# A change to a kernel

A Trainium2 kernel in raw Bass. Each change is traced through the code before it is run; then its result is given, and at the end why.

## The inputs

From the reference program:

~~~python
D_MODEL = 1024
BATCH = 1
SEQ = 128
DEPTH = 1
DEC_BATCH = 1
DEC_SEQ = 512
PAST_LEN = 128
GRID_W = 64
CHUNK = 128
GMLP_WIDTH = 1024
GMLP_GROUPS = 8
GMLP_GROUP_DIM = GMLP_WIDTH // GMLP_GROUPS
SSD_INNER = 2 * D_MODEL
SSD_HEADDIM = 64
SSD_HEADS = SSD_INNER // SSD_HEADDIM
SSD_GROUPS = 4
SSD_HPG = SSD_HEADS // SSD_GROUPS
SSD_STATE = 128
SSD_CONV = 5
SSD_CONV_CH = SSD_INNER + 2 * SSD_GROUPS * SSD_STATE
N_EXPERTS = 16
N_EXPERT_GROUPS = 4
EXPERTS_PER_GROUP = N_EXPERTS // N_EXPERT_GROUPS
TOP_K = 2
D_EXPERT = 512
N_MOD = 6
EPS = 1e-6
IN_PROJ_DIM = 2 * D_MODEL + 2 * GMLP_WIDTH + SSD_INNER + SSD_CONV_CH + 2 * SSD_HEADS
IN_SPLITS = (
    D_MODEL,
    2 * D_MODEL,
    2 * D_MODEL + GMLP_WIDTH,
    2 * D_MODEL + 2 * GMLP_WIDTH,
    2 * D_MODEL + 2 * GMLP_WIDTH + SSD_INNER,
    2 * D_MODEL + 2 * GMLP_WIDTH + SSD_INNER + SSD_CONV_CH,
    2 * D_MODEL + 2 * GMLP_WIDTH + SSD_INNER + SSD_CONV_CH + SSD_HEADS,
)
~~~

The reference program's inputs, by name, type and shape:

~~~text
x_prompt: float32 [1, 128, 1024]
x_sample: float32 [1, 512, 1024]
state_ssd: float32 [1, 1, 2, 32, 64, 128]
c: float32 [1, 1024]
c_ctx: float32 [1024]
w_mod: float32 [1, 1024, 6144]
b_mod: float32 [1, 6144]
norm1_w: float32 [1, 1024]
w_in: float32 [1, 1024, 9280]
gmlp_norm_w: float32 [1, 1024]
gmlp_ws: float32 [1, 8, 128, 128]
gmlp_bs: float32 [1, 8, 128]
conv_w: float32 [1, 5, 3072]
conv_b: float32 [1, 3072]
dt_bias: float32 [1, 2, 32]
a_log: float32 [1, 2, 32]
d_skip: float32 [1, 32]
ssd_norm_w: float32 [1, 2048]
w_branch_a: float32 [1, 1024, 1024]
w_branch_b: float32 [1, 2048, 1024]
w_out: float32 [1, 1024, 1024]
norm2_w: float32 [1, 1024]
router_w: float32 [1024, 16]
router_bias: float32 [16]
w_gate_e: float32 [1, 16, 1024, 512]
w_up_e: float32 [1, 16, 1024, 512]
w_down_e: float32 [1, 16, 512, 1024]
final_norm_w: float32 [1024]
~~~

## The kernel

This version passes the check below. Parts that the changes do not touch are left out, as marked.

~~~python
import concourse.bass as bass
from concourse import mybir
from contextlib import ExitStack
F32 = mybir.dt.float32
F32R = mybir.dt.float32r
BF16 = mybir.dt.bfloat16
I32 = mybir.dt.int32
U32 = mybir.dt.uint32
ALU = mybir.AluOpType
ACT = mybir.ActivationFunctionType
AX = mybir.AxisListType
P = 128
D = 1024
KD = D // P
NC = 5
T = NC * P
LAT = T - P
HALF = T // 2
G = 4
# ... lines 20 to 22 left out
GW = HPG * HD
INNER = G * GW
KI = INNER // P
# ... lines 26 to 30 left out
UNIT = 2048
# ... lines 32 to 34 left out
O_H = 0
O_X = 10240
O_BC = 20480
O_TMP = 28160
O_MG = 33280
O_RAW = 38400
O_HL = 42496
# ... lines 42 to 45 left out
class Kit:
# ... lines 47 to 51 left out
        self.ps = ctx.enter_context(nc.psum_tensor("banks", [P, 8, 512], F32))
    def sem(self, name):
        self.sems.append(self.nc.alloc_semaphore(name=name))
        return self.sems[-1]
# ... lines 56 to 64 left out
    def at(self, off, *dims):
        n = 1
        for d in dims:
            n *= d
        first = max(o for o in REGIONS if o <= off)
        end = min(o for o in REGIONS + (ARENA,) if o >= off + n)
        t = self.placed(f"words_{first}_{end}", first, end - first, F32)
        return self.shaped(t[:, off - first:off - first + n], dims)
# ... lines 73 to 83 left out
    def const(self, name, n=P):
        return self.at(O_K, KOFF["end"])[:, KOFF[name]:KOFF[name] + n]
class Chain:
    def __init__(self, eng, sem):
        self.eng, self.sem, self.n = eng, sem, 0
# ... lines 89 to 95 left out
        self.nc, self.units, self.count, self.first = kit.nc, units, units.shape[0], 0
        self.raw = kit.at(O_RAW, 2, UNIT)
        self.hi, self.lo = kit.rnd(O_HL, 2, UNIT), kit.rnd(O_HL + 2 * UNIT, 2, UNIT)
# ... lines 99 to 109 left out
        self.nc, self.units, self.count = stream.nc, stream.units, stream.count
        self.first, self.n = stream.first, n
        self.raw, self.hi, self.lo = stream.raw, stream.hi, stream.lo
# ... lines 113 to 150 left out
        last = nc.tensor.matmul(out, lhs[1](k), rhs[0](k), start=False, stop=(k == nk - 1))
# ... lines 152 to 154 left out
        last = split3(nc, out(h), [lambda k, x=x: x[:, k, t * P:(t + 1) * P] for x in w],
                      [lambda k, x=x: x[:, k, h * HALF:(h + 1) * HALF] for x in moving], nk)
# ... lines 157 to 164 left out
def stage_modulate(kit, stream, io, scr):
    nc, ps = kit.nc, kit.ps
    WM = [kit.at(o, 4096) for o in (O_H, O_H + 5120, O_MG, O_BC + 2304)]
# ... lines 168 to 172 left out
    cond = kit.at(O_TMP, 16)
    sc = kit.at(O_TMP + 16, 16)
    row = kit.at(O_TMP + 32, 2048)
    brow = kit.at(O_TMP + 2080, 2048)
    n1 = kit.at(O_TMP + 4128, KD)
    AS = kit.at(O_TMP + 4136, 2, KD, 2)
    ssq = kit.at(O_TMP + 4168, NC)
    rr = kit.at(O_TMP + 4173, NC)
    sq = kit.at(O_BC, D)
    full = kit.at(O_BC + 1024, 2, T)
    hi, lo = kit.rnd(O_H, KD, T), kit.rnd(O_H + 5120, KD, T)
    ident = kit.const("ident")
    s_small, s_x, s_w = kit.sem("m_small"), kit.sem("m_x"), [kit.sem(f"m_w{j}") for j in range(4)]
# ... lines 186 to 188 left out
    with nc.Block() as block:
# ... lines 190 to 206 left out
        def _(act):
# ... lines 208 to 217 left out
            for k in range(KD):
# ... lines 219 to 222 left out
                for st, lo_, hi_ in ((0, 0, P), (1, P, T)):
                    b = 2 * (k % 2)
                    src = ps[:, b:b + 2, :].rearrange("p a b -> p (a b)")[:, lo_:hi_]
                    nc.scalar.activation(full[:, k % 2, lo_:hi_], src, ACT.Identity,
                                         scale=AS[:, 1, k, st:st + 1],
                                         bias=AS[:, 0, k, st:st + 1]).then_inc(s_full, 1)
# ... lines 229 to 281 left out
def stage_gmlp(kit, stream, io, scr, ht):
    nc, ps = kit.nc, kit.ps
# ... lines 284 to 289 left out
    nw = kit.at(O_TMP + 3328, KD)
    ssq = kit.at(O_TMP + 3336, NC)
    rr = kit.at(O_TMP + 3341, NC)
# ... lines 293 to 300 left out
    s_sq, s_n = kit.sem("g_squares"), kit.sem("g_norm")
    s_mix, s_m, s_split = kit.sem("g_mixed"), kit.sem("g_product"), kit.sem("g_split")
    s_zero, s_zo = kit.sem("g_zero"), kit.sem("g_zeros_stored")
    with nc.Block() as block:
# ... lines 305 to 400 left out
        def _(dve):
# ... lines 402 to 416 left out
            for g in range(KD):
# ... lines 418 to 429 left out
                nc.vector.tensor_tensor(ya_lo[:, g, :], f, ya_hi[:, g, :].bitcast(F32), ALU.subtract).then_inc(s_n, 1)
# ... lines 431 to 463 left out
def stage_conv(kit, stream, io):
    nc, ps = kit.nc, kit.ps
# ... lines 466 to 469 left out
    X, Bt = kit.at(O_X, NC, INNER), kit.at(O_BC + 5120, NC, G * P)
    BCT = kit.at(O_BC, 2 * G, T)
    ht = [kit.rnd(o, KD, T) for o in (O_H, O_H + 5120)]
    ident = kit.const("ident")
    w = stream.section(n)
    s_in, s_pad, s_t0 = kit.sem("c_in"), kit.sem("c_pad"), kit.sem("c_tile0")
    s_pre, s_cv, s_silu, s_tr, s_x = (kit.sem("c_" + x) for x in ("pre", "conv", "silu", "turned", "x"))
    turned = lambda tile: tile < 20
    dest = lambda tile: post[:, tile % 2, :] if tile < 16 else BCT[:, tile - 16, :]
    raw, whi, wlo = kit.at(O_BC, 512), kit.rnd(O_BC + 512, 512), kit.rnd(O_BC + 1024, 512)
    bias = kit.at(O_BC + 1536, 1)[0:64]
# ... lines 481 to 486 left out
    with nc.Block() as block:
        @block.sync
        def _(sp):
            sp.dma_start(raw, io["w_dt"]).then_inc(d_in, 16)
            sp.dma_start(bias, io["dt_bias"]).then_inc(d_in, 16)
            sp.dma_start(alog, io["a_log"].partition_broadcast(P)).then_inc(d_in, 16)
            sp.dma_start(cw, io["conv_w"].rearrange("p (t k) -> p t k", k=TAPS)).then_inc(s_in, 16)
            sp.dma_start(cb, io["conv_b"]).then_inc(s_in, 16)
# ... lines 495 to 497 left out
        def _(pe):
            def turn(i):
                for t in range(2):
# ... lines 501 to 503 left out
                    pe.wait_ge(s_silu, 2 * tile + 2)
# ... lines 505 to 509 left out
                    last.then_inc(s_tr, 1)
# ... lines 511 to 535 left out
        def _(act):
# ... lines 537 to 539 left out
            nc.scalar.activation(dtT.rearrange("p (h n) -> p h n", h=2), ps[0:64, 0:2, 0:HALF], ACT.Identity,
                                 bias=bias).then_inc(d_act, 1)
# ... lines 542 to 545 left out
            nc.scalar.activation(e, e, ACT.Exp, scale=-1.0).then_inc(d_act, 1)
            nc.scalar.activation(alog, alog, ACT.Exp).then_inc(d_act, 1)
            act.wait_ge(s_in, 32)
            act.wait_ge(s_pad, 3)
            def take_turned(i):
                for t in range(2):
# ... lines 552 to 554 left out
                    act.wait_ge(s_tr, tile + 1)
                    src = ps[:, 4 + 2 * t:6 + 2 * t, :].rearrange("p a b -> p (a b)")[:, 0:T].rearrange("p (c n) -> p c n", c=NC)
                    d = X[:, :, tile * P:(tile + 1) * P] if tile < 16 else Bt[:, :, (tile - 16) * P:(tile - 15) * P]
                    nc.scalar.activation(d, src, ACT.Copy).then_inc(s_x, 1)
            for i in range(n):
# ... lines 560 to 570 left out
                for t in range(2):
# ... lines 572 to 575 left out
                    for a, b, o in ((0, P, 0), (P, T, 2)):
                        nc.scalar.activation(dest(tile)[:, a:b], acc[:, t, a + o:b + o], ACT.Silu,
                                             bias=cb[:, tile:tile + 1]).then_inc(s_silu, 1)
            take_turned(n - 1)
        @block.vector
        def _(dve):
            ch = Chain(dve, d_dve)
            dve.wait_ge(d_hl, 1)
            nc.vector.tensor_tensor(wlo, raw, whi.bitcast(F32), ALU.subtract).then_inc(d_hl, 1)
# ... lines 585 to 610 left out
            dve.wait_ge(s_in, 32)
            dve.wait_ge(s_pad, 3)
            for i in range(n):
                if w.exists(i + 1):
                    w.split_lo(dve, i + 1)
                for t in range(2):
                    tile = 2 * i + t
                    dve.wait_ge(s_pre, 3 * (tile + 1))
                    if i:
                        dve.wait_ge(s_silu, 2 * (tile - 1))
                    for k in range(TAPS):
                        src, tap = pre[:, t, k:k + W0 - 4], cw[:, tile, k:k + 1]
                        if k == 0:
                            nc.vector.tensor_scalar(acc[:, t, :], src, tap, None, ALU.mult).then_inc(s_cv, 1)
# ... lines 625 to 628 left out
def stage_gates(kit, stream, io, scr):
    nc, ps = kit.nc, kit.ps
# ... lines 631 to 633 left out
    s_pe, s_silu, s_t0, s_sig = kit.sem("z_chunk"), kit.sem("z_silu"), kit.sem("z_tile0"), kit.sem("z_sigmoid")
# ... lines 635 to 638 left out
    with nc.Block() as block:
# ... lines 640 to 644 left out
        def _(pe):
            for i in range(nz):
                w.ready(pe, i)
                for c in range(NC):
                    if i:
                        pe.wait_ge(s_silu, NC * (i - 1) + c + 1)
# ... lines 651 to 654 left out
            pe.wait_ge(s_silu, NC * nz)
# ... lines 656 to 665 left out
        def _(act):
            for i in range(nz):
                w.split_hi(act, i + 1)
                for c in range(NC):
# ... lines 670 to 672 left out
                    nc.scalar.activation(zs[:, c, :], ps[:, c, 0:UC], ACT.Silu).then_inc(s_silu, 1)
# ... lines 674 to 686 left out
        def _(pool):
            for i in range(nz):
                for c in range(NC):
                    pool.wait_ge(s_silu, NC * i + c + 1)
                    pool.dma_start(scr["z"][c * P:(c + 1) * P, i * UC:(i + 1) * UC], zs[:, c, :]).then_inc(s_out[c], 16)
            for i in range(ng):
                for t in range(2):
                    pool.wait_ge(s_sig, 2 * i + t + 1)
                    pool.dma_start(scr["gb"][2 * i + t], gs[:, t, :]).then_inc(s_gout[t], 16)
            for c in range(NC):
# ... lines 697 to 703 stand in the diff
    R = kit.at(O_HL + 2048, 4, 512)
    GX, TT, M, XD = (kit.at(O_HL + 4096 + 1024 * j, 2, 512) for j in range(4))
    EX = kit.at(O_TMP, 6, NC, 32)
    DD = kit.at(O_TMP + 960, 2, NC, 32)
    CB = kit.at(O_TMP + 1280, 2, 2, P)
    OF = kit.at(O_TMP + 1792, 2, 2, 256)
    YK = kit.at(O_TMP + 2816, 2, 256)
    DSK = kit.at(O_TMP + 3328, 32)
# ... lines 712 to 717 stand in the diff
    sums = [(kit.const(m), d) for m, d in (("le", 0), ("gt", 0), ("one", 0), ("ge", 1), ("lt", 1), ("one", 1))]
    le, ge, gt, lt = (kit.const(m) for m in ("le", "ge", "gt", "lt"))
    names = ("in", "ex", "exa", "dd", "r", "seg", "g", "a1", "cbp", "cb", "t", "m", "y", "yk", "ev", "xd", "stp",
             "st", "cst")
# ... lines 722 to 727 stand in the diff
    ev = lambda j: 6 * j if j <= NL else 6 * NL + 2 * (j - NL)
    ctx_states = [(d, 0, g) for d in range(2) for g in range(G)]
    fwd = [(0, c, g) for c in (1, 2, 3) for g in range(G)]
    bwd = [(1, c, g) for c in (4, 3, 2) for g in range(G)]
    states = ctx_states + fwd + bwd
    NX, NF = len(ctx_states), len(ctx_states) + len(fwd)
    bank_of = lambda x: 7 if x >= NF or x % 2 else 6
    hb = lambda c: (hB0, hB1)[(4 - c) % 2]
    x_at = {}
    for x, (d, c, g) in enumerate(bwd):
        x_at[subs.index((c, g, 0))] = NF + x
# ... lines 739 to 747 stand in the diff
            for x, (d, c, g) in enumerate(ctx_states):
# ... lines 749 to 756 stand in the diff
                c, g, q = subs[j]
                if j >= 2:
                    pool.wait_ge(s_seg, j - 1)
                for d, mask in ((0, le), (1, ge)):
                    hs = heads4(g, q)
                    av = A[:, c, 32 * d + hs.start:32 * d + hs.stop]
                    nc.gpsimd.tensor_tensor(byhead(R[:, 2 * d + j % 2, :], 4), av.unsqueeze(2).broadcast_to([P, 4, P]),
                                            mask.unsqueeze(1).broadcast_to([P, 4, P]), ALU.mult).then_inc(s_r, 1)
            def weigh(x):
# ... lines 766 to 768 left out
                nc.gpsimd.tensor_tensor(byhead(XD[:, x % 2, :], HPG), byhead(X[:, c, cols(g)], HPG),
# ... lines 770 to 772 left out
            for x in range(NF):
# ... lines 774 to 776 left out
            pool.wait_ge(s_in, 48)
            for j, (c, g, q) in enumerate(subs):
                if j + 2 < NS:
# ... lines 780 to 784 left out
                nc.gpsimd.tensor_tensor(byhead(YK[:, j % 2, :], 4), byhead(X[:, c, g * GW + q * 256:g * GW + (q + 1) * 256], 4),
# ... lines 786 to 788 left out
        def _(pe):
            def state(x):
                d, c, g = states[x]
                pe.wait_ge(s_xd, x + 1)
                if x >= NF:
                    pe.wait_ge(s_st, x - NX)
                elif x >= NX + 2:
                    pe.wait_ge(s_st, x - NX - 1)
# ... lines 797 to 799 left out
                if x < NX:
# ... lines 801 to 806 left out
            def prepare(j):
                c, g, q = subs[j]
                pe.wait_ge(s_r, 2 * j + 2)
                if j >= 2:
                    pe.wait_ge(s_g, j - 1)
                nc.tensor.matmul(ps[:, j % 2, :], gt, R[:, j % 2, :], start=True, stop=False)
                nc.tensor.matmul(ps[:, j % 2, :], lt, R[:, 2 + j % 2, :], start=False, stop=True).then_inc(s_seg, 1)
                if q == 0:
                    gi = j // 2
                    if gi >= 2:
# ... lines 817 to 828 stand in the diff
                if j + 1 < NS:
# ... lines 830 to 835 stand in the diff
                    pe.wait_ge(s_in, 48)
                    pe.wait_ge(s_st, NF - NX)
                if c:
                    pe.wait_ge(s_st, NF - NX + 4 * (4 - c))
                    ct = CT[:, g, c * P:(c + 1) * P]
                    w4 = slice(g * GW + q * 256, g * GW + (q + 1) * 256)
                    nc.tensor.matmul(ps[:, 5 + j % 2, 0:256], ct, hF[:, c - 1, w4], start=True, stop=True)
                    nc.tensor.matmul(ps[:, 5 + j % 2, 256:512], ct, hb(c)[:, w4], start=True, stop=True)
                pe.wait_ge(s_m, j + 1)
                for h in range(4):
                    x0 = g * GW + q * 256 + (h // 2) * P
                    last = nc.tensor.matmul(ps[:, 2 + j % 2, h * P:(h + 1) * P], M[:, j % 2, h * P:(h + 1) * P],
                                            X[:, c, x0:x0 + P], start=True, stop=True)
# ... lines 849 to 854 stand in the diff
                                     ACT.Exp).then_inc(s_exa, 1)
            for x in range(NX):
                act.wait_ge(s_stp, x + 1)
                if x >= 2:
                    act.wait_ge(s_so[x % 2], 16 * (x // 2))
                nc.scalar.activation(SO[:, x % 2, :], ps[:, bank_of(x), :], ACT.Copy).then_inc(s_cst, 1)
            for j, (c, g, q) in enumerate(subs):
# ... lines 862 to 865 left out
                act.wait_ge(s_cb, 2 * (j // 2) + 2)
                for h in range(4):
                    dt = DT[:, c, g * HPG + 4 * q + h:g * HPG + 4 * q + h + 1]
                    nc.scalar.activation(TT[:, j % 2, h * P:(h + 1) * P], CB[:, (j // 2) % 2, 0, :], ACT.Copy,
                                         scale=dt).then_inc(s_a1, 1)
        @block.vector
        def _(dve):
# ... lines 873 to 876 left out
            def carry(x):
                d, c, g = states[x]
                if d == 0:
                    src, dst = hF[:, c - 1, cols(g)], hF[:, c, cols(g)]
                else:
                    src, dst = hb(c)[:, cols(g)], hb(c - 1)[:, cols(g)]
                    dve.wait_ge(s_y, 8 * (4 - c))
                dec = EX[:, 3 * d + 2, c, g * HPG:(g + 1) * HPG].unsqueeze(2).broadcast_to([P, HPG, HD])
                n = x - NX
                nc.vector.tensor_tensor(byhead(HT_[:, x % 2, :], HPG), byhead(src, HPG), dec, ALU.mult).then_inc(s_dd, 1)
# ... lines 887 to 897 stand in the diff
                if gi >= 2:
                    dve.wait_ge(s_a1, 8 * (gi - 1))
                    dve.wait_ge(s_t, 8 * (gi - 1))
                nc.vector.tensor_tensor(CB[:, gi % 2, 0, :], src, le, ALU.mult).then_inc(s_cb, 1)
                nc.vector.tensor_tensor(CB[:, gi % 2, 1, :], src, ge, ALU.mult).then_inc(s_cb, 1)
            def take_y(j):
                c, g, q = subs[j]
                w4 = slice(g * GW + q * 256, g * GW + (q + 1) * 256)
                v = ps[:, 2 + j % 2, :].rearrange("p (a n) -> p a n", a=2)
                n = ev(j)
                dve.wait_ge(s_y, j + 1)
                dve.wait_ge(s_yk, j + 1)
                dst = V1[:, j % 2, :] if c else X[:, c, w4]
# ... lines 911 to 920 left out
                if c:
# ... lines 922 to 924 left out
                    nc.vector.tensor_tensor(X[:, c, w4], dst, OF[:, j % 2, 1, :], ALU.add).then_inc(s_ev, 1)
            masks(0)
            for j, (c, g, q) in enumerate(subs):
                if j % 2 and j + 1 < NS:
                    masks((j + 1) // 2)
                dve.wait_ge(s_a1, 4 * j + 4)
                dve.wait_ge(s_cb, 2 * (j // 2) + 2)
# ... lines 932 to 934 left out
                    nc.vector.scalar_tensor_tensor(out=tt, in0=CB[:, (j // 2) % 2, 1, :], scalar=dt, in1=tt,
                                                   op0=ALU.mult, op1=ALU.add).then_inc(s_t, 1)
                dve.wait_ge(s_t, 4 * j + 4)
                dve.wait_ge(s_g, j + 1)
                if j >= 2:
                    dve.wait_ge(s_y, j - 1)
                nc.vector.tensor_tensor(M[:, j % 2, :], TT[:, j % 2, :], GX[:, j % 2, :], ALU.mult).then_inc(s_m, 1)
                if j:
                    take_y(j - 1)
                if j in x_at:
# ... lines 945 to 1075 stand in the diff
    y = [kit.rnd(o, KI, T) for o in (O_H, O_BC)]
    MG = kit.at(O_MG, KD, T)
    hi, lo = kit.rnd(O_X, KD, T), kit.rnd(O_X + 5120, KD, T)
    gate, v = kit.at(O_TMP + 2560, 2, T), kit.at(O_TMP + 3840, 2, T)
    w = stream.section(8)
    s_g = [kit.sem(f"b_gate{j}") for j in range(2)]
    s_v, s_hi, s_lo = kit.sem("b_merged"), kit.sem("b_hi"), kit.sem("b_lo")
    with nc.Block() as block:
        @block.sync
        def _(sp):
            for i in range(8):
                if i >= 2:
                    sp.wait_ge(s_v, 2 * (i - 2) + 1)
                sp.dma_start(gate[:, i % 2, :], scr["gb"][i]).then_inc(s_g[i % 2], 16)
                w.load(sp, i + 2)
        @block.tensor
        def _(pe):
            for i in range(8):
# ... lines 1094 to 1096 left out
                feature_tile(nc, w.parts(i, KI), 0, y, lambda h: halves(kit, i % 2)[:, h, :], KI).then_inc(w.used, 1)
        @block.scalar
        def _(act):
            for i in range(8):
# ... lines 1101 to 1103 left out
                nc.scalar.activation(hi[:, i, :], v[:, i % 2, :], ACT.Copy).then_inc(s_hi, 1)
        @block.vector
        def _(dve):
            for i in range(8):
# ... lines 1108 to 1114 left out
                dve.wait_ge(s_hi, i + 1)
                nc.vector.tensor_tensor(lo[:, i, :], v[:, i % 2, :], hi[:, i, :].bitcast(F32), ALU.subtract).then_inc(s_lo, 1)
                dve.wait_ge(s_lo, i + 1)
T_G2, T_FN, T_RT = O_TMP, O_TMP + 2048, O_TMP + 3072
# ... lines 1119 to 1123 left out
        self.bias = kit.at(T_RT + 64, NE)
        self.work = T_RT + 64 + NE
def stage_out(kit, stream, io, scr, ex):
    nc, ps = kit.nc, kit.ps
# ... lines 1128 to 1135 left out
    ssq, rr = kit.at(O_MG + 3712, NC), kit.at(O_MG + 3720, NC)
    score = kit.at(O_MG + 3728, NC, NE)
    ident = kit.const("ident")
    w = stream.section(4)
    (s_in, s_x, s_pe, s_x2, s_p, s_a2, s_sq, s_rt, s_ms, s_h2, s_tr, s_ht, s_rr, s_sc) = (
        kit.sem("o_" + v) for v in ("in", "x", "chunk", "x2", "product", "scale", "squares", "root", "mean", "h2",
                                    "turned", "ht", "router", "scores"))
    with nc.Block() as block:
        @block.sync
        def _(sp):
            sp.dma_start(x2, scr["xp"].rearrange("(c p) d -> p c d", p=P)).then_inc(s_x, 16)
            for q, dst in enumerate((G1, S2, A2, G2)):
                for st in range(2):
                    sp.dma_start(dst[:, st, :], scr["mod"][st:st + 1, q * D:(q + 1) * D].partition_broadcast(P)).then_inc(s_in, 16)
            sp.dma_start(N2, io["norm2"].partition_broadcast(P)).then_inc(s_in, 16)
            sp.dma_start(FN, io["fnorm"].partition_broadcast(P)).then_inc(s_in, 16)
            sp.dma_start(Routing(kit).bias, io["router_b"].partition_broadcast(P)).then_inc(s_in, 16)
            sp.dma_start(rw, io["router_w"].rearrange("p (k e) -> p k e", k=KD)).then_inc(s_in, 16)
# ... lines 1154 to 1159 left out
        def _(pe):
# ... lines 1161 to 1165 left out
            def turn(c):
# ... lines 1167 to 1171 left out
                last.then_inc(s_tr, 1)
# ... lines 1173 to 1183 left out
            pe.wait_ge(s_in, 192)
# ... lines 1185 to 1196 left out
        def _(act):
            for i in range(3):
                w.split_hi(act, i + 1)
            def take_turned(c):
                act.wait_ge(s_tr, c + 1)
# ... lines 1202 to 1205 left out
            for c in range(NC):
                act.wait_ge(s_x2, NC * 3 + c + 1)
                if c:
                    act.wait_ge(s_sq, c)
                nc.scalar.activation(sq, x2[:, c, :], ACT.Square, accum_out=ssq[:, c:c + 1]).then_inc(s_sq, 1)
                act.wait_ge(s_ms, 2 * c + 2)
                nc.scalar.activation(rr[:, c:c + 1], rr[:, c:c + 1], ACT.Sqrt).then_inc(s_rt, 1)
# ... lines 1213 to 1219 left out
        def _(dve):
            w.split_lo(dve, 1)
            dve.wait_ge(s_in, 192)
# ... lines 1223 to 1226 left out
            def norm(c):
                st = min(c, 1)
                dve.wait_ge(s_sq, c + 1)
                nc.vector.tensor_scalar(ssq[:, c:c + 1], ssq[:, c:c + 1], 1.0 / D, EPS, ALU.mult, ALU.add).then_inc(s_ms, 1)
                dve.wait_ge(s_ms, 2 * c + 1)
                nc.vector.reciprocal(rr[:, c:c + 1], ssq[:, c:c + 1]).then_inc(s_ms, 1)
# ... lines 1233 to 1254 left out
def stage_route(kit, io, scr, ex):
    nc, ps = kit.nc, kit.ps
# ... lines 1257 to 1259 left out
    at = [r.work]
# ... lines 1261 to 1284 left out
    with nc.Block() as block:
# ... lines 1286 to 1295 left out
        def _(dve):
# ... lines 1297 to 1308 left out
            do(nc.vector.tensor_copy(oneb, kit.const("one")))
# ... lines 1310 to 1342 left out
            src, dst = ext, ca
            for sh in (1, 2, 4, 8):
                do(nc.vector.tensor_copy(dst[:, 0:sh], src[:, 0:sh]))
                do(tt(dst[:, sh:NE], src[:, sh:NE], src[:, 0:NE - sh], ALU.add))
                src, dst = dst, (cb if dst is ca else ca)
# ... lines 1348 to 1360 left out
            one = lambda v: v[0:1]
# ... lines 1362 to 1400 left out
class Experts:
    def __init__(self, kit):
        self.kit, self.nc = kit, kit.nc
# ... lines 1404 to 1408 left out
        self.hi, self.lo = self.kit.rnd(O_X, 3, UNIT), self.kit.rnd(O_X + 3 * UNIT, 3, UNIT)
    def source(self, io, e, q):
        w = io[("wg", "wu", "wd")[q // 2]]
        src = w[e] if isinstance(e, int) else w[bass.ds(e, 1)].rearrange("a p d -> (a p) d")
# ... lines 1413 to 1439 left out
def stage_experts(kit, io, scr, ex):
    nc, ps = kit.nc, kit.ps
# ... lines 1442 to 1446 left out
    ident = kit.const("ident")
# ... lines 1448 to 1453 left out
    row = lambda ap: ap.rearrange("a p d -> (a p) d")
    inner = lambda eng: eng.value_load(r.table[0:1, NMB:NMB + 1], min_val=NE // 2 - 2, max_val=NMB // 2 - 2)
    expert = lambda eng, b: eng.value_load(r.table[0:1, bass.ds(b, 1)], min_val=0, max_val=NE - 1)
    after = lambda u, j: (1, j) if u == 0 else (0, j.plus(1))
    before = lambda u, j: (1, j.plus(-1)) if u == 0 else (0, j)
    count = lambda u, j, more=0: j.times(2, u + 1 + more)
    zero = Pair(None, 0)
    with nc.Block() as block:
# ... lines 1462 to 1491 left out
        def _(pool):
            n = inner(pool)
            def store(u, j):
                pool.wait_ge(y_low, count(u, j))
                pool.wait_ge(y_high, count(u, j))
                pool.dma_start(row(ys[bass.ds(j.times(2, u), 1)]), YB[:, u, :]).then_inc(y_stored[u], 16)
# ... lines 1498 to 1507 left out
        def _(pe):
# ... lines 1509 to 1520 left out
            def gate_and_up(u, j):
# ... lines 1522 to 1525 left out
                for q in range(4):
                    unit_ready(ex.through(u, j, q))
                    hi, lo = ex.hi[:, q % 3, :], ex.lo[:, q % 3, :]
# ... lines 1529 to 1542 left out
            def down(u, j, ready):
# ... lines 1544 to 1548 left out
                for q in (4, 5):
                    unit_ready(ready[q - 4])
                    hi, lo = ex.hi[:, q % 3, :], ex.lo[:, q % 3, :]
# ... lines 1552 to 1576 left out
        def _(act):
# ... lines 1578 to 1585 left out
            def silu_gate(u, j):
# ... lines 1587 to 1589 left out
                nc.scalar.activation(AB, ps[:, 2 * u, :], ACT.Silu).then_inc(silu, 1)
# ... lines 1591 to 1629 left out
        def _(dve):
# ... lines 1631 to 1633 left out
            def take_rows(u, j):
                dve.wait_ge(rows_hi, count(u, j))
                tt(HB[1].rearrange("p k n -> p (k n)"), ps[:, 6:8, :].rearrange("p a b -> p (a b)"),
                   HB[0].rearrange("p k n -> p (k n)").bitcast(F32), ALU.subtract).then_inc(rows_lo, 1)
# ... lines 1638 to 1640 left out
            def take_product(u, j):
                dve.wait_ge(product_hi, count(u, j))
                tt(AT_[1].rearrange("p k n -> p (k n)"), ps[:, 6, :],
                   AT_[0].rearrange("p k n -> p (k n)").bitcast(F32), ALU.subtract).then_inc(product_lo, 1)
# ... lines 1645 to 1677 left out
def stage_combine(kit, io, scr, out):
# ... lines 1679 to 1683 left out
    sq, ssq, rr = kit.at(O_MG, D), kit.at(O_MG + 1024, NC), kit.at(O_MG + 1032, NC)
    O = kit.at(O_MG + 1040, 2, D)
    s_y = [kit.sem(f"f_rows{c}") for c in range(NC)]
    s_sq, s_rt = kit.sem("f_squares"), kit.sem("f_root")
    s_st = [kit.sem(f"f_stored{j}") for j in range(2)]
    s_a, s_m, s_g, s_x2, s_ms, s_n = (kit.sem("f_" + n) for n in ("weighted", "merged", "gated", "x", "mean", "normed"))
    with nc.Block() as block:
        @block.gpsimd
        def _(pool):
            for c in range(NC):
                for k in range(2):
                    pool.indirect_dma_start(out=Y[:, 2 * c + k, :], out_offset=None, in_=scr["ys"],
                                            in_offset=bass.IndirectOffsetOnAxis(ap=r.slot[k][:, c:c + 1], axis=0)).then_inc(s_y[c], 16)
# ... lines 1697 to 1700 left out
        def _(dve):
# ... lines 1702 to 1708 left out
            def mean(c):
                dve.wait_ge(s_sq, c + 1)
                nc.vector.tensor_scalar(ssq[:, c:c + 1], ssq[:, c:c + 1], 1.0 / D, EPS, ALU.mult, ALU.add).then_inc(s_ms, 1)
                dve.wait_ge(s_ms, 2 * c + 1)
                nc.vector.reciprocal(rr[:, c:c + 1], ssq[:, c:c + 1]).then_inc(s_ms, 1)
# ... lines 1714 to 1720 left out
            for c in range(NC):
# ... lines 1722 to 1726 left out
                mean(c)
            norm(NC - 1)
        @block.scalar
        def _(act):
            def weigh(c):
                act.wait_ge(s_y[c], 32)
                nc.scalar.activation(Y[:, 2 * c, :], Y[:, 2 * c, :], ACT.Copy, scale=r.weight[:, 0, c:c + 1]).then_inc(s_a, 1)
            weigh(0)
            weigh(1)
            for c in range(NC):
# ... lines 1737 to 1739 left out
                if c:
                    act.wait_ge(s_sq, c)
                nc.scalar.activation(sq, x2[:, c, :], ACT.Square, accum_out=ssq[:, c:c + 1]).then_inc(s_sq, 1)
                act.wait_ge(s_ms, 2 * c + 2)
                nc.scalar.activation(rr[:, c:c + 1], rr[:, c:c + 1], ACT.Sqrt).then_inc(s_rt, 1)
# ... lines 1745 to 1752 left out
def scratch(nc):
    dram = lambda name, shape: nc.dram_tensor(name, shape, F32, kind="Internal").ap()
    return dict(xp=dram("x_plus_pos", [T, D]), xs=dram("slot_rows", [(NMB + 1) * P, D]), ys=dram("expert_rows", [NMB * P, D]),
                z=dram("silu_z", [T, INNER]), gb=dram("gate_b", [KD, P, T]), mod=dram("modulation", [2, 4 * D]))
def run_stages(kit, io, scr, out, upto=99):
    stream = Weights(kit, "first", io["units"][0:40])
    ht = stage_modulate(kit, stream, io, scr)
    if upto < 1:
        return
    ya = stage_gmlp(kit, stream, io, scr, ht)
    if upto < 2:
        return
    stage_branch_a(kit, stream, io, scr, ya)
    if upto < 3:
        return
    stage_conv(kit, stream, io)
    if upto < 4:
        return
# ... lines 1771 to 1777 stand in the diff
    stream = Weights(kit, "second", io["units"][40:52])
    stage_norm_y(kit, stream, io, scr)
    if upto < 7:
        return
    stage_branch_b(kit, stream, io, scr)
# ... lines 1783 to 1785 left out
    stage_out(kit, stream, io, scr, ex)
    stage_route(kit, io, scr, ex)
    if upto < 9:
        return
    stage_experts(kit, io, scr, ex)
    if upto < 10:
        return
    stage_combine(kit, io, scr, out)
# ... lines 1794 to 1796 left out
def host_layout(i):
# ... lines 1798 to 1801 left out
    ga, gb, u, v, z, xbc, dt = [w_in[:, cut[j]:cut[j + 1]] for j in range(7)]
    def units(w, cols):
        r, n = w.shape
        return w.reshape(r // P, P, n // cols, cols).transpose(2, 1, 0, 3).reshape(n // cols, P, -1)
    stream = [units(v, UC), units(u, UC), units(ga, UC), units(a["w_branch_a"][0], UC), units(xbc, UC), units(z, UC),
# ... lines 1807 to 1813 stand in the diff
    col = lambda w: w.reshape(-1, P).T
    o["norm1"] = col(a["norm1_w"][0])
    o["wsT"] = a["gmlp_ws"][0].transpose(2, 0, 1)
    o["gmlp_nw"] = col(a["gmlp_norm_w"][0])
    o["gmlp_bs"] = a["gmlp_bs"][0].reshape(1, -1)
# ... lines 1819 to 1822 left out
    o["state_t"] = a["state_ssd"][0, 0].reshape(2, INNER, P).transpose(0, 2, 1)
    o["d_skip"] = a["d_skip"].reshape(1, HEADS)
    o["ssd_nw"] = col(a["ssd_norm_w"][0])
    o["norm2"], o["fnorm"] = a["norm2_w"][0].reshape(1, D), a["final_norm_w"].reshape(1, D)
    o["router_w"], o["router_b"] = units(a["router_w"], NE)[0], a["router_bias"].reshape(1, NE)
# ... lines 1828 to 1830 left out
    omega = 1.0 / (10000.0 ** (np.arange(D // 4, dtype=np.float32) / np.float32(D // 4)))
# ... lines 1832 to 1839 left out
    for name, m in (("ident", p == q), ("le", p <= q), ("ge", p >= q), ("gt", p > q), ("lt", p < q), ("one", p >= 0)):
# ... lines 1841 to 1848 left out
def kernel(**inputs):
# ... lines 1850 to 1854 left out
    io = {k: nc.dram_tensor("in_" + k, v.shape, mybir.dt.from_np(v.dtype), kind="ExternalInput").ap()
          for k, v in arrays.items()}
    shapes = dict(y_prompt=(P, D), y_sample=(LAT, D), state=(2, INNER, P))
# ... lines 1858 to 1860 left out
    return (np.asarray(r["out_y_prompt"]).reshape(1, P, D), np.asarray(r["out_y_sample"]).reshape(1, LAT, D),
            np.asarray(r["out_state"]).reshape(1, 1, 2, HEADS, HD, P))
~~~

## The check

Each version is built for the chip and then run in the instruction-level simulator with its race detector on. The run must end, and the outputs must be finite and agree with the reference within bounds. A version can fail by a data race, a semaphore race, a deadlock, NaN or inf, wrong values, a read of memory that it has not written, or a refusal by the build. The simulator fills memory that was never written with NaN and refuses most reads of bytes that still belong to an earlier tile. The race detector takes semaphore waits and drains, with what follows from them, as order. Queue order serves between TensorE's matmuls and transposes, except in the row-tile case below; on another engine it does not order a compute instruction's write after an earlier compute instruction's read, whatever the distance. It also counts as data races, when nothing orders them, two engines on one PSUM bank and 32-partition quadrant, reads included; two matmuls from different row tiles of one tiling mode into one bank and quadrant; and two Pool instructions in which different Q7 cores both read or both write the same 16 partitions, the cores being counted from each operand's start partition. A wait on an engine's compute instruction covers its earlier compute instructions. Most reads of SBUF or PSUM bytes last written under another tensor's name are refused, padding included.

## Change 1, to the kernel above

~~~diff
--- before.py
+++ after.py
@@ -697,7 +697,7 @@
                 pool.wait_ge(s_out[c], 16 * nz)
             for t in range(2):
                 pool.wait_ge(s_gout[t], 16 * ng)
-def stage_ssd(kit, io, out):
+def stage_ssd(kit, io, scr, out):
     nc, ps = kit.nc, kit.ps
     hF, hB0 = kit.at(O_H, 4, INNER), kit.at(O_H + 4 * INNER, INNER)
     hB1 = kit.at(O_HL, INNER)
@@ -712,6 +712,8 @@
     SO = kit.at(O_TMP + 3360, 2, 512)
     HT_ = kit.at(O_RAW, 2, 512)
     V1 = kit.at(O_RAW + 1024, 2, 256)
+    WM, BM, MR = kit.at(O_RAW + 1536, 2, 1024), kit.at(O_RAW + 3584, 2, P), kit.at(O_RAW + 3840, 2, P)
+    cond, sc = kit.at(O_TMP + 4384, 16), kit.at(O_TMP + 4400, 16)
     DT, A = kit.at(O_TMP + 4480, NC, 64), kit.at(O_TMP + 4800, NC, 64)
     X, Bt = kit.at(O_X, NC, INNER), kit.at(O_BC + 5120, NC, G * P)
     BT, CT = kit.at(O_BC, G, T), kit.at(O_BC + 2560, G, T)
@@ -722,6 +724,8 @@
     (s_in, s_ex, s_exa, s_dd, s_r, s_seg, s_g, s_a1, s_cbp, s_cb, s_t, s_m, s_y, s_yk, s_ev, s_xd, s_stp, s_st,
      s_cst) = (kit.sem("s_" + x) for x in names)
     s_so = [kit.sem(f"s_state_stored{j}") for j in range(2)]
+    s_cond, s_silu, s_mod, s_modr = (kit.sem("s_" + x) for x in ("cond", "cond_silu", "mod", "mod_row"))
+    s_w, s_mo = ([kit.sem(f"s_{x}{j}") for j in range(2)] for x in ("mod_weights", "mod_stored"))
     chunks = [4, 3, 2, 1, 0]
     subs = [(c, g, q) for c in chunks for g in range(G) for q in range(2)]
     NS, NL = len(subs), 32
@@ -739,9 +743,23 @@
     cols = lambda g: slice(g * GW, (g + 1) * GW)
     heads4 = lambda g, q: slice(g * HPG + 4 * q, g * HPG + 4 * q + 4)
     byhead = lambda v, n: v.rearrange("p (h n) -> p h n", h=n)
+    NP = 4 * D // P
+    early = {x: i for i, x in enumerate(range(4, NF, 2))}
+    NE_ = len(early)
+    at_sub = {}
+    for i in range(NP - NE_):
+        at_sub[i * NS // (NP - NE_)] = NE_ + i
     with nc.Block() as block:
         @block.sync
         def _(sp):
+            def load_piece(i):
+                if i >= 2:
+                    sp.wait_ge(s_mod, i - 1)
+                sp.dma_start(WM[:, i % 2, :], io["w_mod_rest"][i]).then_inc(s_w[i % 2], 16)
+                sp.dma_start(BM[0:1, i % 2, :], io["b_mod"][:, 2 * D + i * P:2 * D + (i + 1) * P]).then_inc(s_w[i % 2], 16)
+            sp.dma_start(cond, io["cond"]).then_inc(s_cond, 16)
+            load_piece(0)
+            load_piece(1)
             sp.dma_start(hF[:, 0, :], io["state_t"][0]).then_inc(s_in, 16)
             sp.dma_start(hB0, io["state_t"][1]).then_inc(s_in, 16)
             sp.dma_start(DSK, io["d_skip"].partition_broadcast(P)).then_inc(s_in, 16)
@@ -749,8 +767,14 @@
                 sp.wait_ge(s_cst, x + 1)
                 sp.dma_start(out["state"][d, cols(g), :].rearrange("(q p) n -> p q n", p=P),
                              SO[:, x % 2, :].rearrange("p (q n) -> p q n", q=4)).then_inc(s_so[x % 2], 16)
+            for i in range(NP):
+                if i + 2 < NP:
+                    load_piece(i + 2)
+                sp.wait_ge(s_modr, i + 1)
+                sp.dma_start(scr["mod"][:, P * i:P * (i + 1)], MR[0:2, i % 2, :]).then_inc(s_mo[i % 2], 16)
             for j in range(2):
                 sp.wait_ge(s_so[j], 16 * NX // 2)
+                sp.wait_ge(s_mo[j], 16 * NP // 2)
         @block.gpsimd
         def _(pool):
             def decays(j):
@@ -817,12 +841,24 @@
                         pe.wait_ge(s_cb, 2 * (gi - 1))
                     nc.tensor.matmul(ps[:, 4, (gi % 2) * P:(gi % 2 + 1) * P], BT[:, g, c * P:(c + 1) * P],
                                      CT[:, g, c * P:(c + 1) * P], start=True, stop=True).then_inc(s_cbp, 1)
+            def modulate(i):
+                pe.wait_ge(s_w[i % 2], 32 * (i // 2 + 1))
+                if i >= 2:
+                    pe.wait_ge(s_modr, i - 1)
+                o = ps[0:2, 4, 256 + (i % 2) * P:256 + (i % 2 + 1) * P]
+                for k in range(KD):
+                    nc.tensor.matmul(o, sc.rearrange("p (k s) -> p k s", s=2)[:, k, :], WM[:, i % 2, k * P:(k + 1) * P],
+                                     start=(k == 0), stop=False)
+                nc.tensor.matmul(o, kit.const("one")[0:1, 0:2], BM[0:1, i % 2, :], start=False, stop=True).then_inc(s_mod, 1)
             for n, (mask, d) in enumerate(sums):
                 o = ps[:, n // 3, (n % 3) * 160:(n % 3 + 1) * 160]
                 last = nc.tensor.matmul(o, mask, A[:, :, 32 * d:32 * d + 32], start=True, stop=True)
             last.then_inc(s_ex, 1)
+            pe.wait_ge(s_silu, 1)
             for x in range(NF):
                 state(x)
+                if x in early:
+                    modulate(early[x])
             pe.wait_ge(s_exa, 2)
             prepare(0)
             for j, (c, g, q) in enumerate(subs):
@@ -830,6 +866,8 @@
                     prepare(j + 1)
                 if j in x_at:
                     state(x_at[j])
+                if j in at_sub:
+                    modulate(at_sub[j])
                 if j >= 2:
                     pe.wait_ge(s_ev, ev(j - 1))
                 elif j == 0:
@@ -849,6 +887,8 @@
                 last.then_inc(s_y, 1)
         @block.scalar
         def _(act):
+            act.wait_ge(s_cond, 16)
+            nc.scalar.activation(sc, cond, ACT.Silu).then_inc(s_silu, 1)
             act.wait_ge(s_ex, 1)
             for n in range(2):
                 nc.scalar.activation(EX[:, 3 * n:3 * n + 3, :, :].rearrange("p a b c -> p (a b c)"), ps[:, n, 0:480],
@@ -887,11 +927,21 @@
                 dve.wait_ge(s_dd, 3 + n)
                 dve.wait_ge(s_stp, x + 1)
                 nc.vector.tensor_tensor(dst, HT_[:, x % 2, :], ps[:, bank_of(x), :], ALU.add).then_inc(s_st, 1)
+            def take_modulation(i):
+                dve.wait_ge(s_mod, i + 1)
+                if i >= 2:
+                    dve.wait_ge(s_mo[i % 2], 16 * (i // 2))
+                nc.vector.tensor_copy(MR[0:2, i % 2, :], ps[0:2, 4, 256 + (i % 2) * P:256 + (i % 2 + 1) * P]).then_inc(s_modr, 1)
+            for x in range(NX):
+                if x in early:
+                    take_modulation(early[x])
             dve.wait_ge(s_in, 48)
             for x in range(NX, NF):
                 if x >= NX + 4:
                     dve.wait_ge(s_st, x - NX - 3)
                 carry(x)
+                if x in early:
+                    take_modulation(early[x])
             def masks(gi):
                 dve.wait_ge(s_cbp, gi + 1)
                 src = ps[:, 4, (gi % 2) * P:(gi % 2 + 1) * P]
@@ -945,131 +995,103 @@
                     x = x_at[j]
                     dve.wait_ge(s_st, x - NX - 3)
                     carry(x)
+                if j in at_sub:
+                    take_modulation(at_sub[j])
             take_y(NS - 1)
 def stage_norm_y(kit, stream, io, scr):
     nc, ps = kit.nc, kit.ps
     X = kit.at(O_X, NC, INNER)
-    Z = kit.at(O_RAW, 2, INNER)
+    Z = [kit.at(O_HL + o, INNER) for o in (UNIT, 3 * UNIT)]
     hi, lo = kit.rnd(O_H, KI, T), kit.rnd(O_BC, KI, T)
     nw, ssq, rr = kit.at(O_TMP + 2560, KI), kit.at(O_TMP + 2580, NC * G), kit.at(O_TMP + 2600, NC * G)
-    sc, cond = kit.at(O_TMP + 2624, 16), kit.at(O_TMP + 2640, 16)
     sq = kit.at(O_TMP + 2656, GW)
-    row, brow = kit.at(O_TMP + 3168, 2, 512), kit.at(O_TMP + 4192, 512)
-    WM = kit.at(O_HL, 2, 4096)
     ident = kit.const("ident")
-    NM = 8
-    (s_in, s_y, s_ms, s_r, s_sq, s_tr, s_hi, s_lo, s_mod, s_modr, s_b) = (
-        kit.sem("n_" + x) for x in ("in", "y", "mean", "root", "squares", "turned", "hi", "lo", "mod", "mod_row", "bias"))
+    (s_in, s_y, s_ms, s_root, s_r, s_sq, s_tr, s_hi, s_lo) = (
+        kit.sem("n_" + x) for x in ("in", "y", "mean", "root", "scaled", "squares", "turned", "hi", "lo"))
     s_z = [kit.sem(f"n_z{j}") for j in range(2)]
-    s_w = [kit.sem(f"n_w{j}") for j in range(2)]
-    s_mo = [kit.sem(f"n_mod_stored{j}") for j in range(2)]
-    mods = [[0, 1], [2, 3], [4, 5], [6, 7], []]
     w = stream.section(0)
+    bank = lambda c, g: 4 * (c % 2) + g
     with nc.Block() as block:
         @block.sync
         def _(sp):
-            sp.dma_start(nw, io["ssd_nw"]).then_inc(s_in, 16)
-            sp.dma_start(cond, io["cond"]).then_inc(s_in, 16)
-            for c in range(2):
-                sp.dma_start(Z[:, c, :], scr["z"][c * P:(c + 1) * P, :]).then_inc(s_z[c], 16)
-            for m in range(NM):
-                if m >= 2:
-                    sp.wait_ge(s_mod, m - 1)
-                sp.dma_start(WM[:, m % 2, :], io["w_mod"][4 + m]).then_inc(s_w[m % 2], 16)
-                if m % 2 == 0 and m // 2 + 2 < NC:
-                    c = m // 2 + 2
+            for c in range(NC):
+                if c >= 2:
                     sp.wait_ge(s_y, c - 1)
-                    sp.dma_start(Z[:, c % 2, :], scr["z"][c * P:(c + 1) * P, :]).then_inc(s_z[c % 2], 16)
-            sp.wait_ge(s_y, NC)
+                sp.dma_start(Z[c % 2], scr["z"][c * P:(c + 1) * P, :]).then_inc(s_z[c % 2], 16)
+                if c == 1:
+                    sp.dma_start(nw, io["ssd_nw"]).then_inc(s_in, 16)
             for i in w.to_load():
                 w.load(sp, i)
         @block.gpsimd
         def _(pool):
-            for m in range(NM):
-                if m:
-                    pool.wait_ge(s_modr, m)
-                pool.dma_start(brow[0:2, :], io["b_mod"][:, 2048 + 512 * m:2560 + 512 * m].partition_broadcast(2)).then_inc(s_b, 16)
-                pool.wait_ge(s_modr, m + 1)
-                pool.dma_start(scr["mod"][:, 512 * m:512 * (m + 1)], row[0:2, m % 2, :]).then_inc(s_mo[m % 2], 16)
-            for j in range(2):
-                pool.wait_ge(s_mo[j], 16 * NM // 2)
+            for c in range(NC):
+                pool.wait_ge(s_z[c % 2], 16 * (c // 2 + 1))
+                nc.gpsimd.tensor_tensor(X[:, c, :], X[:, c, :], Z[c % 2], ALU.mult).then_inc(s_y, 1)
         @block.tensor
         def _(pe):
-            pe.wait_ge(s_sq, 1)
-            for c in range(NC):
-                for m in mods[c]:
-                    pe.wait_ge(s_w[m % 2], 16 * (m // 2 + 1))
-                    if m >= 2:
-                        pe.wait_ge(s_modr, m - 1)
-                    for k in range(KD):
-                        last = nc.tensor.matmul(ps[0:2, 4 + m % 2, :], sc.rearrange("p (k s) -> p k s", s=2)[:, k, :],
-                                                WM[:, m % 2, k * 512:(k + 1) * 512], start=(k == 0), stop=(k == KD - 1))
-                    last.then_inc(s_mod, 1)
-                pe.wait_ge(s_r, 4 * (c + 1))
+            for c in range(NC):
                 for g in range(G):
-                    if c:
-                        pe.wait_ge(s_lo, 4 * (G * (c - 1) + g + 1))
+                    pe.wait_ge(s_r, G * c + g + 1)
+                    if c >= 2:
+                        pe.wait_ge(s_lo, KI * (c - 2) + 4 * g + 4)
                     for q in range(4):
                         k = 4 * g + q
-                        last = nc.tensor.transpose(ps[:, g, q * P:(q + 1) * P], X[:, c, k * P:(k + 1) * P], ident)
+                        last = nc.tensor.transpose(ps[:, bank(c, g), q * P:(q + 1) * P], X[:, c, k * P:(k + 1) * P], ident)
                     last.then_inc(s_tr, 1)
         @block.scalar
         def _(act):
-            act.wait_ge(s_in, 32)
-            nc.scalar.activation(sc, cond, ACT.Silu).then_inc(s_sq, 1)
-            n = 1
-            for c in range(NC):
+            def squares(c):
                 act.wait_ge(s_y, c + 1)
                 for g in range(G):
-                    if n > 1:
-                        act.wait_ge(s_sq, n)
+                    if c or g:
+                        act.wait_ge(s_sq, G * c + g)
                     nc.scalar.activation(sq, X[:, c, g * GW:(g + 1) * GW], ACT.Square,
                                          accum_out=ssq[:, c * G + g:c * G + g + 1]).then_inc(s_sq, 1)
-                    n += 1
+            def root(c):
                 act.wait_ge(s_ms, 2 * c + 2)
-                nc.scalar.activation(rr[:, c * G:(c + 1) * G], rr[:, c * G:(c + 1) * G], ACT.Sqrt).then_inc(s_sq, 1)
-                n += 1
+                nc.scalar.activation(rr[:, c * G:(c + 1) * G], rr[:, c * G:(c + 1) * G], ACT.Sqrt).then_inc(s_root, 1)
+            squares(0)
+            root(0)
+            act.wait_ge(s_in, 16)
+            for c in range(NC):
+                if c + 1 < NC:
+                    squares(c + 1)
                 for g in range(G):
                     act.wait_ge(s_tr, G * c + g + 1)
                     for q in range(4):
                         k = 4 * g + q
-                        nc.scalar.activation(hi[:, k, c * P:(c + 1) * P], ps[:, g, q * P:(q + 1) * P],
+                        nc.scalar.activation(hi[:, k, c * P:(c + 1) * P], ps[:, bank(c, g), q * P:(q + 1) * P],
                                              ACT.Copy, scale=nw[:, k:k + 1]).then_inc(s_hi, 1)
-            act.wait_ge(s_mod, NM)
+                    if g == 1 and c + 1 < NC:
+                        root(c + 1)
             w.split_hi(act, 0)
         @block.vector
         def _(dve):
-            def gated(c):
-                dve.wait_ge(s_z[c % 2], 16 * (c // 2 + 1))
-                nc.vector.tensor_tensor(X[:, c, :], X[:, c, :], Z[:, c % 2, :], ALU.mult).then_inc(s_y, 1)
-            def modulation_row(m):
-                dve.wait_ge(s_mod, m + 1)
-                dve.wait_ge(s_b, 16 * (m + 1))
-                if m >= 2:
-                    dve.wait_ge(s_mo[m % 2], 16 * (m // 2))
-                nc.vector.tensor_tensor(row[0:2, m % 2, :], ps[0:2, 4 + m % 2, :], brow[0:2, :], ALU.add).then_inc(s_modr, 1)
-            gated(0)
-            for c in range(NC):
-                dve.wait_ge(s_sq, 1 + 5 * c + 4)
-                dve.wait_ge(s_y, c + 1)
+            def mean(c):
                 sl = slice(c * G, (c + 1) * G)
+                dve.wait_ge(s_sq, G * (c + 1))
                 nc.vector.tensor_scalar(ssq[:, sl], ssq[:, sl], 1.0 / GW, EPS, ALU.mult, ALU.add).then_inc(s_ms, 1)
                 dve.wait_ge(s_ms, 2 * c + 1)
                 nc.vector.reciprocal(rr[:, sl], ssq[:, sl]).then_inc(s_ms, 1)
-                dve.wait_ge(s_sq, 1 + 5 * c + 5)
+            def scale(c):
+                dve.wait_ge(s_root, c + 1)
                 for g in range(G):
                     v = X[:, c, g * GW:(g + 1) * GW]
                     nc.vector.tensor_scalar(v, v, rr[:, c * G + g:c * G + g + 1], None, ALU.mult).then_inc(s_r, 1)
+            mean(0)
+            scale(0)
+            for c in range(NC):
                 if c + 1 < NC:
-                    gated(c + 1)
-                for m in mods[c]:
-                    modulation_row(m)
-                for k in range(KI):
-                    dve.wait_ge(s_hi, KI * c + 4 * (k // 4) + 4)
-                    src, g, q = slice(c * P, (c + 1) * P), k // 4, k % 4
-                    nc.vector.scalar_tensor_tensor(out=lo[:, k, src], in0=ps[:, g, q * P:(q + 1) * P],
-                                                   scalar=nw[:, k:k + 1], in1=hi[:, k, src].bitcast(F32),
-                                                   op0=ALU.mult, op1=ALU.subtract).then_inc(s_lo, 1)
+                    mean(c + 1)
+                for g in range(G):
+                    dve.wait_ge(s_hi, KI * c + 4 * g + 4)
+                    for q in range(4):
+                        k, src = 4 * g + q, slice(c * P, (c + 1) * P)
+                        nc.vector.scalar_tensor_tensor(out=lo[:, k, src], in0=ps[:, bank(c, g), q * P:(q + 1) * P],
+                                                       scalar=nw[:, k:k + 1], in1=hi[:, k, src].bitcast(F32),
+                                                       op0=ALU.mult, op1=ALU.subtract).then_inc(s_lo, 1)
+                    if g == 1 and c + 1 < NC:
+                        scale(c + 1)
             w.split_lo(dve, 0)
 def stage_branch_b(kit, stream, io, scr):
     nc, ps = kit.nc, kit.ps
@@ -1771,7 +1793,7 @@
     stage_gates(kit, stream, io, scr)
     if upto < 5:
         return
-    stage_ssd(kit, io, out)
+    stage_ssd(kit, io, scr, out)
     if upto < 6:
         return
     kit.recycle()
@@ -1807,7 +1829,8 @@
               units(gb, UC), units(a["w_branch_b"][0], P), units(a["w_out"][0], UC)]
     o = {"units": np.concatenate(stream, 0)}
     o["w_dt"] = units(dt, 64)[0]
-    o["w_mod"] = units(a["w_mod"][0], 512)
+    o["w_mod"] = units(a["w_mod"][0][:, :2 * D], 512)
+    o["w_mod_rest"] = units(a["w_mod"][0][:, 2 * D:], P)
     o["b_mod"] = a["b_mod"][0][None]
     o["cond"] = np.stack([a["c_ctx"], a["c"][0]], 0).reshape(2, KD, P).transpose(2, 1, 0).reshape(P, 16)
     o["x"] = np.concatenate([a["x_prompt"][0], a["x_sample"][0]], 0)
~~~

### Trace

1. The hunks, in order.
 - `stage_ssd` takes `scr`.
 - New buffers: `WM`, `BM`, `MR` from `O_RAW + 1536`; `cond`, `sc` at `O_TMP + 4384` and `+4400`.
 - New semaphores: `s_cond`, `s_silu`, `s_mod`, `s_modr`, `s_w[2]`, `s_mo[2]`.
 - Schedule: `NP` pieces, `early` by state index, `at_sub` by sub-block.
 - Sync queue: piece loads, then stores of `MR` to `scr["mod"]`.
 - PE: `modulate(i)` writes `ps[0:2, 4, 256...]`, in the state loop and the main loop.
 - ACT: Silu of `cond`. DVE: `take_modulation(i)` copies bank 4 to `MR`.
 - `stage_norm_y`: modulation removed, `Z` moved into `O_HL`, gating moved to Pool, transposes over eight banks.
 - Call site and host layout: `w_mod` keeps the first 2D columns, `w_mod_rest` is cut in pieces of 128.

2. Buffer space. `V1` ends at `O_RAW + 1536`. `WM` takes 2048 words to 3584, `BM` 256 to 3840, `MR` 256 to 4096, and `O_HL - O_RAW` is 4096, so the region is exactly full. `SO` ends at 3360 + 1024 = 4384, `cond` runs to 4400, `sc` to 4416, and `DT` starts at 4480. No overlap.

3. Who writes the new operands first? `cond` is loaded with `s_cond`, and ACT has `act.wait_ge(s_cond, 16)` before it writes `sc`; PE has `pe.wait_ge(s_silu, 1)` before the state loop. `WM` and `BM` are two DMAs per piece on `s_w[i % 2]`, and PE waits `32 * (i // 2 + 1)`. Piece i+2 is loaded only after `sp.wait_ge(s_mod, i + 1)`, so no two pieces share a semaphore while both are in flight ahead of that wait. The bias matmul has K = 1 from partition 0 on both operands. Closed.

4. Schedule numbers. `NP` = 4096 / 128 = 32. `NX` = 8, `NF` = 8 + 12 = 20. `early` is {4:0, 6:1, 8:2, 10:3, 12:4, 14:5, 16:6, 18:7}, so `NE_` = 8 and 24 pieces remain. With `NS` = 40, `at_sub` has keys floor(5i/3): 0, 1, 3, 5, 6, 8, 10, 11, ..., 38. All distinct, so 32 pieces in all; `s_mo` ends at 16 · 16 = 256 each, which matches `16 * NP // 2`.

5. Can it deadlock? Pieces 0 and 1 are loaded before the state stores. Piece 2 is issued after the eight `s_cst` stores, which need only states 0 to 7, and `modulate(2)` comes at x = 8. In the main loop PE runs `modulate(at_sub[j])` before `pe.wait_ge(s_m, j + 1)`, and DVE takes it after M(j). From DVE, `modulate(i)` needs only `s_modr` of i - 1, that is, takes 0 to i-2, which lie earlier in DVE's order. No cycle appears in the printed lines.

6. Accumulation bits in bank 4. `modulate` opens with `start=(k == 0)`, which clears the bits of bank 4 in quadrant 0. Its nine matmuls are consecutive on PE, and the CB product in the same bank is a single start-and-stop matmul, so no open group loses its bits. Values are safe here.

7. Bank 4 between engines. The two halves of the modulation area are 256 to 383 and 384 to 511, both in bank 4, partitions 0 and 1, quadrant 0. The Trainium skill's PSUM page says a collision goes by bank and quadrant, disjoint columns included, so alternating halves does not separate PE from DVE. Is `modulate(i)` ordered after `take_modulation(i - 1)`?
 - PE: `if i >= 2: pe.wait_ge(s_modr, i - 1)`. The value i - 1 covers takes 0 to i-2 only.
 - DVE: take i-1 starts at `dve.wait_ge(s_mod, i)`, that is, as soon as `modulate(i - 1)` ends.

8. First trip, i = 1. PE at x = 4 runs `modulate(0)` and `s_mod` becomes 1. DVE may then read `ps[0:2, 4, 256:384]`. PE goes through state(5) and state(6) and reaches `modulate(1)` with no `s_modr` wait at all, since `i >= 2` is false; its `s_w[1] >= 32` was served by a load issued at the start. It writes `ps[0:2, 4, 384:512]`. Could state(5) or state(6) bring the order indirectly? Their printed wait is `s_xd`, from Pool; a few lines of `state` and `weigh` are left out, but they are unchanged. `s_modr` is waited on only by sync and by `modulate`. DVE's next increment after take 0 is take 1 itself, which needs `modulate(1)`, so no older semaphore from DVE can carry that order either: for x below 8 there is no DVE instruction between take 0 and take 1. The two accesses are unordered on every schedule.

9. Middle trip, x = 10, i = 3. State(10) waits `s_st >= 10 - 8 - 1 = 1`, which is carry(8). `take_modulation(2)` follows carry(8) on DVE, so it is not covered; `modulate(3)` waits `s_modr >= 2`, takes 0 and 1. The sync queue does not help: load of piece 3 waits `s_mod >= 2`, behind `s_modr >= 1`. Again unordered.

10. Main loop, j = 1, i = 9. PE runs `prepare(2)`, which writes CB for gi = 1 into bank 4 and raises `s_cbp` to 2. DVE at j = 1 then runs `masks(1)` over all partitions of bank 4. PE proceeds to `modulate(9)`, whose wait is `s_modr >= 8`. `masks(1)` comes after the ninth take on DVE, so that wait does not cover it: a second collision, PE writing quadrant 0 while DVE reads it. The old code was separated there, because PE reaches the next CB product only behind `pe.wait_ge(s_m, ...)`, which lies after the masks in DVE's order. Later odd keys such as 3, 5 and 11 repeat the pattern.

11. `stage_norm_y`, briefly. `Z` sits at `O_HL + 2048` and `+6144`, the slot-1 halves of the split buffers, while the stage splits unit 0 only. The Pool product waits `s_z`; reloads wait `s_y` of c - 1; PE waits `s_r`, and from c = 2 on `s_lo` of 16(c-2) + 4g + 4 before rewriting bank 4(c%2) + g. DVE reads a bank after all four `s_hi` of that group. `root(c + 1)` waits `mean(c + 1)`, which DVE issues before its group loop. Nothing fails there.

12. Weighing. Space, first writes, counts and progress hold. The PE write against the DVE read in bank 4, quadrant 0 is unordered from the second piece on, certain by the wait counts, and comes before any later stage. The masks collision is second. The forecast is a data race reported on PSUM bank 4 in `stage_ssd`.

Verdict before the run: it fails with a data race (chance of passing: 3 in 100).

### Result

The version failed with a data race.

~~~text
PsumBankConflict: PSUM bank conflict (core 0): DVE READ(banks) and the earlier PE WRITE(banks) both use PSUM bank 4, partitions 0-31, and nothing orders them: the earlier instruction is PE instruction #4453 and engine DVE is only synchronized with PE instructions through #4444.
Prior Instruction I-6799 :  PE Matmult wait:S[s_mod_weights1]>=32 out=[dt.float32@banks_set+2432:[[4096, 2], [1, 128]]] in=[dt.float32@words_38400_42496_49_set+2560:[[4096, 128], [1, 128]], dt.float32@words_28160_33280_56_set+4400:[[5120, 128], [1, 2]]] start_tensor_calc=True stop_tensor_calc=False tile_size=(128, 32) tile_position=(0, 0) 
Current Instruction I-8102 : DVE TensorCopy wait:S[s_mod]>=1 out=[dt.float32@words_38400_42496_49_set+3840:[[4096, 2], [1, 128]]] in=[dt.float32@banks_set+2304:[[4096, 2], [1, 128]]]  update:S[s_mod_row]++1
~~~

## Trying a fix

Steps 7 and 8 found it: I-6799 opens modulate(1) (word 2432, s_mod_weights1), unordered against take 0's read at 2304; #4444 likely ends modulate(0). Every bank-4 writer must wait for earlier readers: modulate for the previous take and masks (step 10), the CB product for takes.

~~~diff
--- before.py
+++ after.py
@@ -840,10 +840,11 @@
                     if gi >= 2:
                         pe.wait_ge(s_cb, 2 * (gi - 1))
+                    pe.wait_ge(s_modr, NE_ + sum(k < j - 1 for k in at_sub))
                     nc.tensor.matmul(ps[:, 4, (gi % 2) * P:(gi % 2 + 1) * P], BT[:, g, c * P:(c + 1) * P],
                                      CT[:, g, c * P:(c + 1) * P], start=True, stop=True).then_inc(s_cbp, 1)
             def modulate(i):
                 pe.wait_ge(s_w[i % 2], 32 * (i // 2 + 1))
-                if i >= 2:
-                    pe.wait_ge(s_modr, i - 1)
+                if i:
+                    pe.wait_ge(s_modr, i)
                 o = ps[0:2, 4, 256 + (i % 2) * P:256 + (i % 2 + 1) * P]
                 for k in range(KD):
@@ -868,4 +869,5 @@
                     state(x_at[j])
                 if j in at_sub:
+                    pe.wait_ge(s_cb, 2 * ((j + 1) // 2 + 1))
                     modulate(at_sub[j])
                 if j >= 2:
~~~

Each PE write in bank 4 now waits for all DVE reads of what PE wrote there before: 8 early takes plus the keys below j - 1 for a CB product, and both masks of each issued product for a modulation. The takes and masks waited on need only PE work already issued, so no cycle shows. The last key, 38, asks s_cb for 40, the total. What remains is a hidden fault in a later stage or a left-out line. Chance of passing: 86 in 100.

The patched version passed the check.

The run confirms that the three changed waits, which stand in two hunks, together clear the check; none was tested alone, and the patched version was not run on a chip. It cures the fault with real order and keeps all 32 pieces. It gives up PE writing one half of bank 4 while DVE reads the other. At even keys from j = 6 on the `s_cb` wait adds no order, since `s_m` already covers those masks. No other place in the printed lines needs mending.

## Why change 1 failed

The rule that decides the case goes by bank and quadrant, disjoint columns included; the check and the Trainium skill's PSUM page both state it. So the two column halves of the modulation area count as one place between PE and DVE.

Before the change, bank 4 held only the CB products in `stage_ssd`. PE rewrote it behind `pe.wait_ge(s_m, j + 1)`, and DVE raises that count after the masks of the product written before.

A chip can be harmed: that page reports `PSUM_COLLISION`, status 1004 and wrong reads when the accesses overlap. Whether these meet depends on timing.

The trace in hindsight. Steps 7 and 8 decided the case, and the run bears them out. Step 10's masks collision is in no message, but it follows from the code: at j = 1 the patched version waits for `s_cb` 4. The same collision stands one key earlier, at j = 0: `masks(0)` follows take 7 while `modulate(8)` waited only for `s_modr` 7; the new wait asks `s_cb` 2.

The trace missed a third kind of pair, a CB product against a take, for example `prepare(0)` against take 7 and `prepare(2)` against take 8. The new wait `NE_ + sum(...)` gives 8 and 9 there. Step 8 leaned on left-out lines of `state` and `weigh`; the message settles them for that pair. Step 12's "from the second piece on" is too wide if it is read as every piece: where two keys lie two apart, such as 1 and 3, PE at the later key has already waited for `s_m` 3, and DVE raises that after the take at key 1, so at key 3 only the masks are unordered. Keys one apart, such as 0 and 1 or 5 and 6, have no such order. Step 11's `stage_norm_y` stands unchanged in the patched version, which passes.

To carry over. When a second matmul output moves into free columns of a PSUM bank already in use, double-buffering by columns separates nothing between engines: check that each PE write there is ordered after every earlier read in that bank and quadrant, the previous buffer's and the older tenant's included.
